# A change to a kernel

A Trainium2 kernel in raw Bass. Each change is traced through the code before it is run; then its result is given, and at the end why.

## The inputs

From the reference program:

~~~python
D_MODEL = 1024
BATCH = 1
SEQ = 256
DEPTH = 2
CHUNK = 64
N_A_LAYERS = max(1, DEPTH // 2)
N_B_LAYERS = DEPTH - N_A_LAYERS
N_HEADS = 16
HEAD_DIM = D_MODEL // N_HEADS
Q_BLOCK = 128
CONV_K = 31
N_EXPERTS = 16
N_GROUPS = 4
EXPERTS_PER_GROUP = N_EXPERTS // N_GROUPS
TOP_K = 2
D_EXPERT = D_MODEL
MOE_BLOCK = 256
ALPHA = (2.0 * DEPTH) ** 0.25
BETA = (8.0 * DEPTH) ** -0.25
LN_EPS = 1e-5
kernel_name = "yoco_conformer_fox_grouped_moe_deepnorm"
_drawn_inputs = setup_inputs
def setup_inputs(seed: int = 0) -> dict:
    key = jax.random.key(seed)
    ks = jax.random.split(key, 32)
    D, H, F, E = D_MODEL, N_HEADS, D_EXPERT, N_EXPERTS
    f32 = jnp.float32
    def nrm(i, shape, scale):
        return jax.random.normal(ks[i], shape, f32) * scale
    w_kvf = jnp.concatenate([
        nrm(20, (D, D), D ** -0.5),
        nrm(21, (D, D), BETA * D ** -0.5),
        nrm(22, (D, H), 0.1 * D ** -0.5)], axis=1)
    return {
        "x": nrm(0, (BATCH, SEQ, D), 1.0),
        "c": nrm(1, (BATCH, D), 1.0),
        "w_ada": nrm(2, (DEPTH, D, 6 * D), 0.1 * D ** -0.5),
        "b_ada": nrm(3, (DEPTH, 6 * D), 0.01),
        "ln_mix_g": 1.0 + nrm(4, (DEPTH, D), 0.02),
        "ln_mix_b": nrm(5, (DEPTH, D), 0.02),
        "ln_ffn_g": 1.0 + nrm(6, (DEPTH, D), 0.02),
        "ln_ffn_b": nrm(7, (DEPTH, D), 0.02),
        "w_pw1": nrm(8, (N_A_LAYERS, D, 2 * D), D ** -0.5),
        "b_pw1": nrm(9, (N_A_LAYERS, 2 * D), 0.01),
        "w_dw": nrm(10, (N_A_LAYERS, CONV_K, 1, D), CONV_K ** -0.5),
        "b_dw": nrm(11, (N_A_LAYERS, D), 0.01),
        "conv_ln_g": 1.0 + nrm(12, (N_A_LAYERS, D), 0.02),
        "conv_ln_b": nrm(13, (N_A_LAYERS, D), 0.02),
        "w_pw2": nrm(14, (N_A_LAYERS, D, D), BETA * D ** -0.5),
        "b_pw2": nrm(15, (N_A_LAYERS, D), 0.01),
        "w_ada_kv": nrm(16, (D, 2 * D), 0.1 * D ** -0.5),
        "b_ada_kv": nrm(17, (2 * D,), 0.01),
        "w_kvf": w_kvf,
        "b_f": 1.0 + 4.0 * jax.random.uniform(ks[23], (H,), f32),
        "w_q": nrm(24, (N_B_LAYERS, D, D), D ** -0.5),
        "w_o": nrm(25, (N_B_LAYERS, D, D), BETA * D ** -0.5),
        "router_w": nrm(26, (D, E), D ** -0.5),
        "router_b": nrm(27, (E,), 0.01),
        "w_gate": nrm(28, (DEPTH, E, D, F), D ** -0.5),
        "w_up": nrm(29, (DEPTH, E, D, F), D ** -0.5),
        "w_down": nrm(30, (DEPTH, E, F, D), BETA * F ** -0.5),
    }
def setup_inputs(seed=0):
    import zlib
    import numpy as np
    out = dict(_drawn_inputs(seed))
    spreads = {}
    factors = {'b_pw1': 3.617, 'conv_ln_g': 3.615, 'b_ada_kv': 4.046}
    for name, (base, spread) in spreads.items():
        noise = np.random.default_rng([zlib.crc32(name.encode()), seed]).standard_normal(out[name].shape)
        drawn = base * np.exp(spread * noise) if base else spread * noise
        out[name] = __import__('jax').numpy.asarray(drawn.astype(out[name].dtype))
    for name, factor in factors.items():
        out[name] = (out[name] * factor).astype(out[name].dtype)
    return out
~~~

## The kernel

This version passes the check below. Parts that the changes do not touch are left out, as marked.

~~~python
# ... lines 1 to 3 stand in the diff
from concourse import mybir
F32 = mybir.dt.float32
I32 = mybir.dt.int32
ALU = mybir.AluOpType
ACT = mybir.ActivationFunctionType
# ... lines 9 to 16 stand in the diff
def trunk_kernel(nc, x, c, w_ada, b_ada, ln_mix_g, ln_mix_b, ln_ffn_g, ln_ffn_b,
                 w_pw1, b_pw1, w_dw, b_dw, conv_ln_g, conv_ln_b, w_pw2, b_pw2,
                 w_ada_kv, b_ada_kv, w_kvf, b_f, w_q, w_o,
                 router_w, router_b, w_gate, w_up, w_down, out):
    DEPTH, E, D, F = w_gate.shape
    SEQ = x.shape[1]
# ... lines 23 to 26 left out
    TT = SEQ // P
    KD = D // P
    KH = KD // 2
    HALF = D // 2
# ... lines 31 to 38 stand in the diff
    SHIFTED = SEQ + 4 * (FOURS - 1)
    ADA_G = 4
# ... lines 41 to 47 left out
    L_MOE0 = L_ADA1_G0 + ADA_G
    L_ADA1_G1 = L_MOE0 + 6 * E
    L_WK = L_ADA1_G1 + ADA_G
    L_WV = L_WK + 2
    L_WQ = L_WV + 2
# ... lines 53 to 61 stand in the diff
        return w.rearrange("(h p k) f -> h p k f", h=2, p=P)
    wide_ada = [[w_ada[l, :, g * 2048:(g + 1) * 2048].rearrange("(p j k) f -> j p k f", j=ADA_G, k=2)
# ... lines 64 to 72 left out
    gate_h = w_gate.rearrange("l e (h p k) f -> (l e) h p k f", h=2, p=P)
    up_h = w_up.rearrange("l e (h p k) f -> (l e) h p k f", h=2, p=P)
    down_h = w_down.rearrange("l e (h p k) f -> (l e) h p k f", h=2, p=P)
    ctx = ExitStack()
    with ctx:
        def sb(name, shape, dt=F32):
# ... lines 79 to 89 stand in the diff
        colv = sb("colv", [P, KD, NROWS])
# ... lines 91 to 96 left out
        ident = sb("ident", [P, P])
        before = sb("before", [P, P])
        upto = sb("upto", [P, P])
# ... lines 100 to 106 stand in the diff
        eps = sb("eps", [P, 1])
# ... lines 108 to 118 left out
        r_w = sb("r_w", [P, TT, E])
# ... lines 120 to 126 stand in the diff
        def part(n, **kw):
# ... lines 128 to 141 stand in the diff
        colrows = part(D)
        brow = part(D)
        SG = part(2 * SEQ, to="p (b t) -> p b t", b=2)
        crstd = part(SEQ)
        taps4 = CV[:, KD - 1, :].rearrange("p (g k m) -> p g k m", g=4, k=KD)
        at[0] = 0
# ... lines 148 to 153 left out
        nfc = part(SEQ)
        hflat = hs[:, :, :].rearrange("p t d -> p (t d)")
        PR = hflat[:, 0:1152].rearrange("p (b n) -> p b n", b=3)
        PRT = hflat[:, 1152:1920].rearrange("p (b n) -> p b n", b=2)
        at[0] = 3 * KD * SEQ
# ... lines 159 to 166 stand in the diff
        c_in = sem("c_in")
# ... lines 168 to 189 left out
        spread_used = sem("spread_used")
        h_ready = sem("h_ready")
# ... lines 192 to 208 left out
        logits_done = sem("logits_done")
# ... lines 210 to 213 left out
        routed = sem("routed")
        G_built = sem("G_built")
        GW_built = sem("GW_built")
        X_summed = sem("X_summed")
# ... lines 218 to 224 stand in the diff
        hhT_copied = sem("hhT_copied")
        GW_turned = sem("GW_turned")
        GWT_copied = sem("GWT_copied")
        down_done = sem("down_done")
        yb_copied = sem("yb_copied")
# ... lines 230 to 271 left out
        SPREADS0 = 10
# ... lines 273 to 287 stand in the diff
            def load_pair(index, w):
# ... lines 289 to 301 stand in the diff
            load_wide(L_ADA0_G1, wide_ada[0][1])
# ... lines 303 to 315 left out
        def _(pool):
# ... lines 317 to 319 left out
            pool.memset(ident[:, :], 0.0).then_inc(consts, 1)
            pool.memset(before[:, :], 1.0).then_inc(consts, 1)
            pool.memset(upto[:, :], 1.0).then_inc(consts, 1)
            pool.memset(cmask[:, :], 0.0).then_inc(consts, 1)
            pool.memset(ones[:, :], 1.0).then_inc(consts, 1)
# ... lines 325 to 332 stand in the diff
            pool.wait_ge(consts, 10)
            pool.affine_select(out=ident[:, :], in_=ident[:, :], compare_op=ALU.not_equal, fill=1.0, base=0,
                               pattern=[[1, P]], channel_multiplier=-1).then_inc(consts, 1)
            pool.affine_select(out=before[:, :], in_=before[:, :], compare_op=ALU.is_gt, fill=0.0, base=0,
                               pattern=[[1, P]], channel_multiplier=-1).then_inc(consts, 1)
            pool.affine_select(out=upto[:, :], in_=upto[:, :], compare_op=ALU.is_ge, fill=0.0, base=0,
                               pattern=[[1, P]], channel_multiplier=-1).then_inc(consts, 1)
# ... lines 340 to 354 left out
            for h in range(2):
                pool.dma_start(wf[:, KH * h:KH * (h + 1), :],
                              w_kvf[HALF * h:HALF * (h + 1), 2 * D:2 * D + HEADS].rearrange("(p k) e -> p k e", p=P)).then_inc(router_in, 16)
# ... lines 358 to 360 left out
            for i, f in enumerate(CONV_PE):
                if i >= 2:
                    pool.wait_ge(shift_used, 4 * (i - 1))
                for q in range(4):
# ... lines 365 to 373 stand in the diff
                for q in range(4):
                    src = w.rearrange("(g q n) -> q g n", g=n, q=4)[q:q + 1]
                    act.dma_start(tile[32 * q:32 * q + 1, :, :], src).then_inc(signal, 16)
            for t in range(TT):
                act.dma_start(xs[:, t, :], x[0, t * P:(t + 1) * P, :]).then_inc(x_in, 16)
# ... lines 379 to 398 left out
            def layer_norm_root():
                act.wait_ge(y_ready, norms[0] // TT + 1)
                for t in range(TT):
                    act.activation(hs[:, t, :], PS[:, 2 * t:2 * t + 2, :].rearrange("p b n -> p (b n)"),
                                   ACT.Copy).then_inc(y_read, 1)
# ... lines 404 to 407 left out
            def moe(l):
# ... lines 409 to 442 stand in the diff
            for f in range(KD):
# ... lines 444 to 510 left out
            for t in range(TT):
                act.wait_ge(x_done, t + 1)
                act.dma_start(out[0, t * P:(t + 1) * P, :], xs[:, t, :]).then_inc(out_done, 16)
            act.wait_ge(out_done, 16 * TT)
# ... lines 515 to 527 stand in the diff
                    ins.then_inc(half_free, owed[0])
                    owed[0] = 0
            def ada_load(index, j, bank):
                arrived(index + j)
                for kk in range(2):
# ... lines 533 to 547 left out
            spreads = [0]
# ... lines 549 to 559 left out
            def spread_mod(tile, v):
                def row(i):
                    q = 2 * (v % 2) + i
                    return 32 * q, tile[32 * q:32 * q + 1, v // 2, :]
                spread_row(row)
# ... lines 565 to 573 stand in the diff
                for b in range(4):
# ... lines 575 to 581 stand in the diff
            def project(index, banks, done=None, chunk_ready=None):
                for h in range(2):
                    arrived(index + h)
                    for kk in range(KH):
# ... lines 586 to 600 left out
            def project_T(index, banks, done):
                for h in range(2):
                    arrived(index + h)
                    for kk in range(KH):
                        k = KH * h + kk
                        for f in range(KD):
                            last = pe.matmul(PS[:, banks + f // 2, (f % 2) * SEQ:(f % 2 + 1) * SEQ],
                                             quarter(index + h, kk, KH)[:, f * P:(f + 1) * P], hT[:, k, :],
                                             start=(k == 0 and f % 2 == 0), stop=(k == KD - 1),
                                             skip_group_check=True)
# ... lines 611 to 624 left out
            def moe(index, l):
# ... lines 626 to 649 left out
                if l == 0:
# ... lines 651 to 767 stand in the diff
                last.then_inc(y_ready, 1)
            n_pe = ctx.enter_context(pe.register("blocks_pe"))
            pe.reg_mov(n_pe, 0)
            pe.wait_ge(consts, CONSTS)
# ... lines 772 to 780 left out
            for q in range(4):
                for s in range(4):
                    of_shift = colv[:, :, s:TAPS:4]
                    last = pe.matmul(PS[32 * s:32 * s + 32, 1, 64 * q:64 * (q + 1)].rearrange("p (k m) -> p k m", k=KD)[:, :, 0:of_shift.shape[2]],
                                     ident[:, 32 * q:32 * q + 32], of_shift, start=True, stop=True,
                                     tile_position=(0, 32 * s), skip_group_check=True)
# ... lines 787 to 952 left out
        def _(dve):
            chain = [0]
            def link(ins):
                chain[0] += 1
                ins.then_inc(dchain, 1)
                dve.wait_ge(dchain, chain[0])
            turned, adas, spreads, norms, ys = [0], [0], [0], [0], [0]
# ... lines 960 to 970 left out
            def spread_banks():
                n = spreads[0]
                dve.wait_ge(spread, n + 1)
                spreads[0] += 1
                b = 4 + 2 * (n % 2)
                return PS[:, b:b + 2, :].rearrange("p b n -> p (b n)")
            def with_row(dst, src, op, done=None):
                row = spread_banks()
                for t in range(TT):
                    last = dve.tensor_tensor(dst[:, t, :], src[:, t, :], row, op)
                    if done is not None:
                        last.then_inc(done, 1)
                if done is not None:
                    return
# ... lines 985 to 994 stand in the diff
            hn = [0]
            def close_sublayer(ada_next=None, done=None):
                ys[0] += 1
                row = spread_banks()
# ... lines 999 to 1029 left out
            def moe(l):
# ... lines 1031 to 1056 left out
                link(dve.tensor_tensor(r_wn[:, :, 0:E], r_w[:, :, :], r_s[:, :].unsqueeze(2).to_broadcast([P, TT, E]), ALU.mult))
                dve.wait_ge(pos_done, l + 1)
                dve.wait_ge(sel_ready, l + 1)
                link(dve.scalar_tensor_tensor(out=r_pos[:, :, 0:E],
# ... lines 1061 to 1068 stand in the diff
                link(dve.tensor_scalar(blocks_i[:, :], r_n[:, :], 1.0, None, ALU.max))
# ... lines 1070 to 1123 stand in the diff
            dve.wait_ge(c_acted, 1)
            dve.tensor_copy(crep[:, :, :], cact[:, :].unsqueeze(2).to_broadcast([P, KD, 32])).then_inc(c_spread, 1)
# ... lines 1126 to 1139 left out
            for step, f, *taps in DVE_STEPS:
# ... lines 1141 to 1146 left out
                first, count = taps
                first = (first,) if isinstance(first, int) else first
                for i in range(count):
                    for fc, j0 in zip(f, first):
# ... lines 1151 to 1155 left out
                        else:
                            dve.wait_ge(dchain, tap_done[fc])
                            ins = dve.scalar_tensor_tensor(out=CV[:, fc, :], in0=U[:, fc, j:j + SEQ],
# ... lines 1159 to 1238 left out
def kernel(**inputs):
# ... lines 1240 to 1245 left out
    for name in _INS:
        a = _np.ascontiguousarray(inputs[name])
        arrays[f"in_{name}_dram"] = a
        args.append(nc.dram_tensor(f"in_{name}_dram", a.shape, _mybir.dt.from_np(a.dtype), kind="ExternalInput").ap())
    shape = arrays["in_x_dram"].shape
    args.append(nc.dram_tensor("out_0_dram", shape, _mybir.dt.float32, kind="ExternalOutput").ap())
# ... lines 1252 to 1254 left out
~~~

## The check

Each version is built for the chip and then run in the instruction-level simulator with its race detector on. The run must end, and the outputs must be finite and agree with the reference within bounds. A version can fail by a data race, a semaphore race, a deadlock, NaN or inf, wrong values, a read of memory that it has not written, or a refusal by the build. The simulator fills memory that was never written with NaN and refuses most reads of bytes that still belong to an earlier tile. The race detector takes semaphore waits and drains, with what follows from them, as order. Queue order serves between TensorE's matmuls and transposes, except in the row-tile case below; on another engine it does not order a compute instruction's write after an earlier compute instruction's read, whatever the distance. It also counts as data races, when nothing orders them, two engines on one PSUM bank and 32-partition quadrant, reads included; two matmuls from different row tiles of one tiling mode into one bank and quadrant; and two Pool instructions in which different Q7 cores both read or both write the same 16 partitions, the cores being counted from each operand's start partition. A wait on an engine's compute instruction covers its earlier compute instructions. Most reads of SBUF or PSUM bytes last written under another tensor's name are refused, padding included.

## Change 1, to the kernel above

~~~diff
--- before.py
+++ after.py
@@ -1,3 +1,4 @@
+import collections
 import math
 from contextlib import ExitStack
 import concourse.bass as bass
@@ -9,8 +10,8 @@
 AX = mybir.AxisListType
 P = 128
 BANK = 512
-SLOTS = 32
-STRIPS = 4
+SMALL = 32
+LARGE = 64
 RING = 8
 MASKED = -1e30
 LN_EPS = 1e-5
@@ -31,8 +32,7 @@
     PAD = TAPS - 1
     ALPHA = (2.0 * DEPTH) ** 0.25
     assert (D, F, TT, HD, E, DEPTH) == (1024, 1024, 2, 64, GROUPS * PER, 2)
-    QUART = D // STRIPS
-    assert HALF == BANK and SLOTS * STRIPS == P
+    assert HALF == BANK and LARGE == 2 * SMALL and 2 * LARGE == P
     ROW_BA, ROW_BB, ROW_BDW, ROW_LNG, ROW_LNB = range(TAPS, TAPS + 5)
     NROWS = TAPS + 5
     FOURS = (TAPS + 3) // 4
@@ -53,9 +53,25 @@
     L_ADA1_G2 = L_WQ + 2
     L_WO = L_ADA1_G2 + ADA_G
     L_MOE1 = L_WO + 2
-    UNROLL = 4
-    TURN = 6 * UNROLL
-    assert TURN % RING == 0 and E % UNROLL == 0
+    LOADS = L_MOE1 + 6 * E
+    EXTRA = 0
+    home, earlier, visit, opens = [], [], [], {}
+    waiting, last_in, visits = collections.deque(range(RING)), {}, collections.Counter()
+    for i in range(LOADS):
+        l = next((l for l, first in enumerate((L_MOE0, L_MOE1)) if first <= i < first + 6 * E), None)
+        if l is not None and i == (L_MOE0, L_MOE1)[l] + RING:
+            for s in range(RING, RING + EXTRA):
+                waiting.appendleft(s)
+                opens[i + s - RING] = l
+        if l is None:
+            waiting = collections.deque(s for s in waiting if s < RING)
+        s = waiting.popleft()
+        waiting.append(s)
+        home.append(s)
+        earlier.append(None if i in opens else last_in.get(s))
+        last_in[s] = i
+        visits[s] += 1
+        visit.append(visits[s])
     def halves(w):
         return w.rearrange("(h k p) f -> h p k f", h=2, p=P)
     def long_halves(w):
@@ -79,11 +95,13 @@
             return ctx.enter_context(nc.sbuf_tensor(name, shape, dt))
         def sem(name):
             return ctx.enter_context(nc.semaphore(name))
+        def slot(index):
+            return ring[:, home[index], :] if home[index] < RING else spare
         ring = sb("ring", [P, RING, KH * D])
         xs = sb("xs", [P, TT, D])
         hs = sb("hs", [P, TT, D])
-        hT = sb("hT", [P, KD, SEQ])
-        work = sb("work", [P, 7168])
+        work = sb("work", [P, 7168 + KD * SEQ])
+        hT = work[:, 7168:7168 + KD * SEQ].rearrange("p (k t) -> p k t", k=KD)
         modv = [sb(f"modv{l}", [P, 3, BANK]) for l in range(DEPTH)]
         modkv = sb("modkv", [P, 1, BANK])
         lnrows = sb("lnrows", [P, D])
@@ -100,7 +118,7 @@
         ones = sb("ones", [P, P])
         ones_d = sb("ones_d", [P, P])
         lane = sb("lane", [P, 32])
-        slot1 = sb("slot1", [P, SEQ + SLOTS])
+        slot1 = sb("slot1", [P, SMALL + SEQ + LARGE])
         cmask = sb("cmask", [P, P])
         plus1 = sb("plus1", [P, 3])
         later = sb("later", [P, 2 * GROUPS, PER])
@@ -120,7 +138,7 @@
         r_pos = sb("r_pos", [P, TT, E + 1])
         r_wn = sb("r_wn", [P, TT, E + 1])
         r_s = sb("r_s", [P, TT])
-        r_over = sb("r_over", [1, E, SEQ // SLOTS])
+        r_over = work[0:1, 4900:4900 + E * (SEQ // SMALL)].rearrange("o (e m) -> o e m", e=E)
         r_n = sb("r_n", [1, E])
         blocks_i = sb("blocks_i", [1, E], I32)
         at = [0]
@@ -128,14 +146,16 @@
             a = work[:, at[0]:at[0] + n]
             at[0] += n
             return a.rearrange(kw["to"], **{k: v for k, v in kw.items() if k != "to"}) if kw else a
-        Xg = part(QUART)
-        XT = part(QUART, to="p (c s) -> p c s", c=2)
+        Xg = part(BANK)
+        XT = part(KH * P, to="p (k c) -> p k c", k=KH)
         hh = part(BANK)
-        hhT = part(KH * 2 * SLOTS, to="p (c s) -> p c s", c=KH)
+        hhT = part(KH * P)
         yb = part(BANK)
-        G = part(TT * SLOTS, to="p (t s) -> p t s", t=TT)
-        GW = part(TT * P, to="p (t r s) -> p t r s", t=TT, r=STRIPS)
+        G = part(TT * LARGE, to="p (t s) -> p t s", t=TT)
+        GW = part(TT * P, to="p (t c) -> p t c", t=TT)
         GWT = part(SEQ)
+        assert at[0] <= 7168 + KD * SEQ - EXTRA * KH * D
+        spare = work[:, 7168 + KD * SEQ - KH * D:7168 + KD * SEQ]
         at[0] = 0
         U = part(KD * (SEQ + PAD + 1), to="p (k t) -> p k t", k=KD)
         CV = part(KD * SEQ, to="p (k t) -> p k t", k=KD)
@@ -159,8 +179,9 @@
         ltok, fq, rmax, nmax, rsum, rinv = (part(TT * HEADS, to="p (t h) -> p t h", t=TT) for _ in range(6))
         PS = ctx.enter_context(nc.psum_tensor("PS", [P, 8, BANK], F32))
         B_GATE, B_UP, B_Y, B_M = 4, 5, 6, 7
-        GU_BANK, X_BANK, GWT_BANK, HT_BANK, DOWN_BANK = 4, 5, 6, 7, 4
-        landed = [sem(f"landed{i}") for i in range(RING)]
+        GATE_BANK, UP_BANK, X_BANK, HT_BANK = 4, 5, 6, 7
+        GWT_BANK, DOWN_BANK = GATE_BANK, UP_BANK
+        landed = [sem(f"landed{i}") for i in range(RING + EXTRA)]
         half_free = sem("half_free")
         consts = sem("consts")
         colrows_in = sem("colrows_in")
@@ -218,7 +239,10 @@
         X_copied = sem("X_copied")
         X_turned = sem("X_turned")
         XT_copied = sem("XT_copied")
+        gate_done = sem("gate_done")
+        half_done = sem("half_done")
         gate_up_done = sem("gate_up_done")
+        half_down = sem("half_down")
         sil_ready = sem("sil_ready")
         hh_ready = sem("hh_ready")
         hh_turned = sem("hh_turned")
@@ -273,15 +297,13 @@
         block = ctx.enter_context(nc.Block())
         @block.sync
         def _(sp):
-            def load(index, source, turn=0):
-                if isinstance(turn, int):
-                    if index + 1 > RING:
-                        sp.wait_ge(half_free, index + 1 - RING)
-                else:
-                    sp.wait_ge(half_free, turn + (index + 1 - RING))
-                n = source.shape[-2]
-                sp.dma_start(ring[:, index % RING, :].rearrange("p (k f) -> p k f", k=n),
-                             source).then_inc(landed[index % RING], 16)
+            def load(index, source):
+                if index in opens:
+                    sp.wait_ge(logits_done, opens[index] + 1)
+                elif earlier[index] is not None:
+                    sp.wait_ge(half_free, earlier[index] + 1)
+                sp.dma_start(slot(index).rearrange("p (k f) -> p k f", k=source.shape[1]),
+                             source).then_inc(landed[home[index]], 16)
             def load_wide(index, w):
                 for j in range(ADA_G):
                     load(index + j, w[j])
@@ -289,13 +311,10 @@
                 for h in range(2):
                     load(index + h, w[h])
             def load_experts(index, l):
-                with sp.Fori(0, E // UNROLL) as turn:
-                    for i in range(UNROLL):
-                        e = turn * UNROLL + (l * E + i)
-                        for m, (w, h) in enumerate(((gate_h, 0), (up_h, 0), (gate_h, 1), (up_h, 1),
-                                                    (down_h, 0), (down_h, 1))):
-                            load(index + 6 * i + m,
-                                 w[bass.ds(e, 1), h].rearrange("o p k f -> (o p) k f"), turn * TURN)
+                for e in range(E):
+                    for m, (w, h) in enumerate(((gate_h, 0), (up_h, 0), (gate_h, 1), (up_h, 1),
+                                                (down_h, 0), (down_h, 1))):
+                        load(index + 6 * e + m, w[l * E + e, h])
             sp.dma_start(cact[:, :], c.rearrange("o (p k) -> (o p) k", p=P)).then_inc(c_in, 16)
             load_wide(L_ADA0_G0, wide_ada[0][0])
             load_wide(L_PW1, wide_pw1)
@@ -325,8 +344,8 @@
             pool.memset(ones_d[:, :], 1.0 / D).then_inc(consts, 1)
             pool.memset(plus1[:, :], 1.0).then_inc(consts, 1)
             pool.memset(eps[:, :], LN_EPS).then_inc(consts, 1)
-            slot1i = hflat[:, 0:SEQ + SLOTS].bitcast(I32)
-            pool.iota(slot1i, [[1, SEQ + SLOTS]], base=1 - SLOTS, channel_multiplier=0).then_inc(consts, 1)
+            slot1i = hflat[:, 0:SMALL + SEQ + LARGE].bitcast(I32)
+            pool.iota(slot1i, [[1, SMALL + SEQ + LARGE]], base=1 - SMALL, channel_multiplier=0).then_inc(consts, 1)
             for v in range(PER):
                 last = pool.memset(later[:, :, v:v + 1], float(PER - 1 - v))
             last.then_inc(consts, 1)
@@ -365,9 +384,21 @@
                     last = pool.tensor_tensor(stacks(i)[:, q], lane[:, :].unsqueeze(1).to_broadcast([P, FOURS, 32]),
                                               taps4[:, q, f, :].unsqueeze(2).to_broadcast([P, FOURS, 32]), ALU.mult)
                 last.then_inc(stack_ready, 1)
+            passes = ctx.enter_context(pool.register("passes_pool"))
+            pool.reg_mov(passes, 0)
+            def free_tiles(l):
+                pool.wait_ge(routed, l + 1)
+                with pool.Fori(0, E) as e:
+                    blocks = pool.value_load(blocks_i[0:1, bass.ds(e, 1)], min_val=1, max_val=SEQ // SMALL)
+                    pool.reg_add(passes, passes, (blocks + 1) // 2)
+                    for signal, tiles in ((half_done, 2), (gate_up_done, 2), (half_down, 1), (down_done, 1)):
+                        pool.wait_ge(signal, passes)
+                        pool.sem_inc(half_free, tiles)
+            free_tiles(0)
             pool.wait_ge(spread_used, SPREADS0)
             for r, w in enumerate((ln_mix_g, ln_mix_b, ln_ffn_g, ln_ffn_b)):
                 pool.dma_start(lnrows[32 * r:32 * r + 1, :], w[1:2, :]).then_inc(rows_in[1], 16)
+            free_tiles(1)
         @block.scalar
         def _(act):
             def load_bias(tile, w, n, signal):
@@ -409,34 +440,37 @@
                 act.wait_ge(lmax_ready, l + 1)
                 act.activation(r_ex[:, :, :], r_ex[:, :, :], ACT.Exp).then_inc(lexp_ready, 1)
                 def take_x(n):
-                    act.wait_ge(X_summed, n)
-                    act.activation(Xg, PS[:, X_BANK, 0:QUART], ACT.Copy).then_inc(X_copied, 1)
-                def gate(n):
-                    act.wait_ge(gate_up_done, n)
-                    act.activation(hh[64:P, :], PS[0:64, GU_BANK, :], ACT.Silu).then_inc(sil_ready, 1)
-                def take_result(n):
+                    act.wait_ge(X_summed, n + l)
+                    act.activation(Xg, PS[:, X_BANK, :], ACT.Copy).then_inc(X_copied, 1)
+                def large():
+                    n = act.snap(n_act) + 1
+                    act.wait_ge(gate_done, n)
+                    act.activation(hh, PS[:, GATE_BANK, :], ACT.Silu).then_inc(sil_ready, 1)
+                    take_x(n + 1)
                     act.wait_ge(hh_turned, n)
-                    act.activation(hhT.rearrange("p c s -> p (c s)"), PS[:, HT_BANK, 0:KH * 2 * SLOTS],
-                                   ACT.Copy).then_inc(hhT_copied, 1)
+                    act.activation(hhT, PS[:, HT_BANK, :], ACT.Copy).then_inc(hhT_copied, 1)
                     act.wait_ge(down_done, n)
                     act.activation(yb, PS[:, DOWN_BANK, :], ACT.Copy).then_inc(yb_copied, 1)
+                    act.reg_add(n_act, n_act, 1)
+                def small():
+                    n = act.snap(n_act) + 1
+                    act.wait_ge(gate_up_done, n)
+                    act.activation(hh[64:P, :], PS[0:64, GATE_BANK, :], ACT.Silu).then_inc(sil_ready, 1)
+                    take_x(n + 1)
+                    act.wait_ge(hh_turned, n)
+                    act.activation(hhT[:, 0:KH * LARGE], PS[:, HT_BANK, 0:KH * LARGE], ACT.Copy).then_inc(hhT_copied, 1)
+                    act.wait_ge(down_done, n)
+                    act.activation(yb, PS[:, DOWN_BANK, :], ACT.Copy).then_inc(yb_copied, 1)
+                    act.reg_add(n_act, n_act, 1)
                 act.wait_ge(routed, l + 1)
                 take_x(act.snap(n_act) + 1)
                 with act.Fori(0, E) as e:
-                    blocks = act.value_load(blocks_i[0:1, bass.ds(e, 1)], min_val=1, max_val=SEQ // SLOTS)
+                    blocks = act.value_load(blocks_i[0:1, bass.ds(e, 1)], min_val=1, max_val=SEQ // SMALL)
                     with act.If(blocks > 1):
-                        with act.Fori(0, blocks - 1):
-                            n = act.snap(n_act) + 1
-                            gate(n)
-                            take_x(n + 1)
-                            take_result(n)
-                            act.reg_add(n_act, n_act, 1)
-                    n = act.snap(n_act) + 1
-                    gate(n)
-                    with act.If(e < E - 1):
-                        take_x(n + 1)
-                    take_result(n)
-                    act.reg_add(n_act, n_act, 1)
+                        with act.Fori(0, blocks // 2):
+                            large()
+                    with act.If(blocks % 2 > 0):
+                        small()
             n_act = ctx.enter_context(act.register("blocks_act"))
             act.reg_mov(n_act, 0)
             copy_hT()
@@ -515,13 +549,9 @@
         @block.tensor
         def _(pe):
             def quarter(index, k, n):
-                return ring[:, index % RING, :].rearrange("p (k f) -> p k f", k=n)[:, k, :]
-            def arrived(index, turn=None):
-                rounds = index // RING
-                if turn is None:
-                    pe.wait_ge(landed[index % RING], 16 * (rounds + 1))
-                else:
-                    pe.wait_ge(landed[index % RING], turn * (16 * TURN // RING) + 16 * (rounds + 1))
+                return slot(index).rearrange("p (k f) -> p k f", k=n)[:, k, :]
+            def arrived(index):
+                pe.wait_ge(landed[home[index]], 16 * visit[index])
             owed = [0]
             def behind(ins):
                 if owed[0]:
@@ -565,9 +595,6 @@
             def spread_ln(r):
                 spread_row(lambda i: (32 * r, lnrows[32 * r:32 * r + 1, i * BANK:(i + 1) * BANK]))
             hs_turned = [0]
-            hs_by_chunk = hs[:, :, :].rearrange("s t (h p k) -> s t h k p", h=2, k=KH)
-            def hs_chunk(t, h, k):
-                return hs_by_chunk[:, t, h, k, :]
             def turn_h():
                 n = hs_turned[0]
                 pe.wait_ge(h_ready, 2 * n + 2)
@@ -575,7 +602,7 @@
                     for k in (2 * b, 2 * b + 1):
                         for t in range(TT):
                             last = pe.transpose(PS[:, b, (k % 2) * SEQ + t * P:(k % 2) * SEQ + (t + 1) * P],
-                                                hs_chunk(t, k // KH, k % KH), ident[:, :])
+                                                hs[:, t, k * P:(k + 1) * P], ident[:, :])
                     last.then_inc(h_turned, 1)
                 hs_turned[0] += 1
                 pe.wait_ge(hT_copied, 4 * (n + 1))
@@ -651,117 +678,124 @@
                     zero_sums()
                     pe.wait_ge(ada_added, 5)
                 def sum_x(n):
-                    pe.wait_ge(G_built, n)
+                    pe.wait_ge(G_built, n + l)
                     for t in range(TT):
-                        for q in range(STRIPS):
-                            chunks = hs_by_chunk[:, t, q // 2, 2 * (q % 2):2 * (q % 2) + 2, :]
-                            last = pe.matmul(PS[SLOTS * q:SLOTS * (q + 1), X_BANK, 0:QUART], G[:, t, :],
-                                             chunks, start=(t == 0),
-                                             stop=(t == TT - 1), tile_position=(0, SLOTS * q),
-                                             skip_group_check=True)
+                        for h in range(2):
+                            last = pe.matmul(PS[LARGE * h:LARGE * (h + 1), X_BANK, :], G[:, t, :],
+                                             hs[:, t, h * HALF:(h + 1) * HALF], start=(t == 0), stop=(t == TT - 1),
+                                             tile_position=(0, LARGE * h), skip_group_check=True)
                     last.then_inc(X_summed, 1)
                 def turn_x(n):
-                    pe.wait_ge(X_copied, n)
-                    for cc in range(2):
-                        last = pe.transpose(PS[:, X_BANK, QUART + cc * P:QUART + (cc + 1) * P],
-                                            Xg[:, cc * P:(cc + 1) * P], ident[:, :])
+                    pe.wait_ge(X_copied, n + l)
+                    for kk in range(KH):
+                        last = pe.transpose(PS[:, X_BANK, kk * P:(kk + 1) * P], Xg[:, kk * P:(kk + 1) * P], ident[:, :])
                     last.then_inc(X_turned, 1)
-                def gate_up(n, load, turn, frees):
-                    pe.wait_ge(XT_copied, n)
-                    for h in range(2):
-                        arrived(load + 2 * h, turn)
-                        arrived(load + 2 * h + 1, turn)
-                        for kk in range(KH):
-                            q, cc = 2 * h + kk // 2, kk % 2
-                            for strip in range(STRIPS):
-                                half = strip % 2
-                                last = pe.matmul(PS[SLOTS * strip:SLOTS * (strip + 1), GU_BANK, :],
-                                                 XT[:, cc, SLOTS * q:SLOTS * (q + 1)],
-                                                 quarter(load + 2 * h + strip // 2, kk, KH)[:, half * BANK:(half + 1) * BANK],
-                                                 start=(h == 0 and kk == 0), stop=(h == 1 and kk == KH - 1),
-                                                 tile_position=(0, SLOTS * strip), skip_group_check=True)
-                        if h == 0 and frees:
-                            last.then_inc(half_free, 2)
-                    last.then_inc(gate_up_done, 1)
-                def turn_gw_await_hh(n, frees):
+                def turn_gw(n):
                     pe.wait_ge(GW_built, n)
                     for t in range(TT):
-                        if t == TT - 1:
-                            pe.wait_ge(hh_ready, n)
-                        last = pe.transpose(PS[:, GWT_BANK, t * P:(t + 1) * P],
-                                            GW[:, t, :, :].rearrange("p r s -> p (r s)"), ident[:, :])
-                        if frees and t == 0:
-                            last.then_inc(half_free, 2)
+                        last = pe.transpose(PS[:, GWT_BANK, t * P:(t + 1) * P], GW[:, t, :], ident[:, :])
                     last.then_inc(GW_turned, 1)
-                def turn_hh(n):
+                def combine(n):
+                    pe.wait_ge(yb_copied, n + l + 1)
+                    pe.wait_ge(GWT_copied, n + l + 1)
+                    for t in range(TT):
+                        for h in range(2):
+                            pe.matmul(PS[:, 2 * t + h, :], GWT[LARGE * h:LARGE * (h + 1), t * P:(t + 1) * P],
+                                      yb[LARGE * h:LARGE * (h + 1), :], start=False, stop=False,
+                                      skip_group_check=True)
+                def columns(tile, k, half):
+                    return quarter(tile, k, KH)[:, half * BANK:(half + 1) * BANK]
+                def large(load):
+                    n = pe.snap(n_pe) + 1
+                    def product(tile, h, bank, signal):
+                        arrived(tile)
+                        for kk in range(KH):
+                            for half in range(2):
+                                last = pe.matmul(PS[LARGE * half:LARGE * (half + 1), bank, :],
+                                                 XT[:, kk, LARGE * h:LARGE * (h + 1)], columns(tile, kk, half),
+                                                 start=(h == 0 and kk == 0), stop=(h == 1 and kk == KH - 1),
+                                                 tile_position=(0, LARGE * half), skip_group_check=True)
+                        if signal is not None:
+                            last.then_inc(signal, 1)
+                    pe.wait_ge(XT_copied, n + l)
+                    product(load, 0, GATE_BANK, None)
+                    combine(n - 1)
+                    product(load + 1, 0, UP_BANK, half_done)
+                    product(load + 2, 1, GATE_BANK, gate_done)
+                    product(load + 3, 1, UP_BANK, gate_up_done)
+                    sum_x(n + 1)
+                    pe.wait_ge(hh_ready, n)
                     for cc in range(KH):
-                        last = pe.transpose(PS[:, HT_BANK, cc * 2 * SLOTS:(cc + 1) * 2 * SLOTS],
+                        last = pe.transpose(PS[:, HT_BANK, cc * P:(cc + 1) * P],
+                                            hh.rearrange("s (p k) -> s k p", k=KH)[:, cc, :], ident[:, :])
+                    last.then_inc(hh_turned, 1)
+                    turn_gw(n)
+                    turn_x(n + 1)
+                    pe.wait_ge(hhT_copied, n)
+                    for h in range(2):
+                        arrived(load + 4 + h)
+                        for kk in range(KH):
+                            for half in range(2):
+                                last = pe.matmul(PS[LARGE * half:LARGE * (half + 1), DOWN_BANK, :],
+                                                 hhT[:, kk * P + LARGE * h:kk * P + LARGE * (h + 1)],
+                                                 columns(load + 4 + h, kk, half),
+                                                 start=(h == 0 and kk == 0), stop=(h == 1 and kk == KH - 1),
+                                                 tile_position=(0, LARGE * half), skip_group_check=True)
+                        last.then_inc((half_down, down_done)[h], 1)
+                    pe.wait_ge(GWT_copied, n + l + 1)
+                    pe.reg_add(n_pe, n_pe, 1)
+                def small(load):
+                    n = pe.snap(n_pe) + 1
+                    pe.wait_ge(XT_copied, n + l)
+                    for h in range(2):
+                        arrived(load + 2 * h)
+                        arrived(load + 2 * h + 1)
+                        for kk in range(KH):
+                            for strip in range(4):
+                                last = pe.matmul(PS[SMALL * strip:SMALL * (strip + 1), GATE_BANK, :],
+                                                 XT[:, kk, LARGE * h:LARGE * h + SMALL],
+                                                 columns(load + 2 * h + strip // 2, kk, strip % 2),
+                                                 start=(h == 0 and kk == 0), stop=(h == 1 and kk == KH - 1),
+                                                 tile_position=(0, SMALL * strip), skip_group_check=True)
+                                if h == 1 and kk == strip == 0:
+                                    last.then_inc(gate_done, 1)
+                        last.then_inc((half_done, gate_up_done)[h], 1)
+                        if h == 0:
+                            combine(n - 1)
+                    sum_x(n + 1)
+                    pe.wait_ge(hh_ready, n)
+                    turn_gw(n)
+                    for cc in range(KH):
+                        last = pe.transpose(PS[:, HT_BANK, cc * LARGE:(cc + 1) * LARGE],
                                             hh[64:P, :].rearrange("s (p k) -> s k p", k=KH)[:, cc, :], ident[64:P, 64:P])
                     last.then_inc(hh_turned, 1)
-                def down(n, load, turn, frees):
+                    turn_x(n + 1)
                     pe.wait_ge(hhT_copied, n)
                     for h in range(2):
-                        arrived(load + 4 + h, turn)
+                        arrived(load + 4 + h)
                         for kk in range(KH):
                             for half in range(2):
                                 strip = 2 * half + kk % 2
-                                last = pe.matmul(PS[SLOTS * strip:SLOTS * (strip + 1), DOWN_BANK, :],
-                                                 hhT[:, kk, SLOTS * h:SLOTS * (h + 1)],
-                                                 quarter(load + 4 + h, kk, KH)[:, half * BANK:(half + 1) * BANK],
+                                last = pe.matmul(PS[SMALL * strip:SMALL * (strip + 1), DOWN_BANK, :],
+                                                 hhT[:, kk * LARGE + SMALL * h:kk * LARGE + SMALL * (h + 1)],
+                                                 columns(load + 4 + h, kk, half),
                                                  start=(h == 0 and kk < 2), stop=(h == 1 and kk >= KH - 2),
-                                                 tile_position=(0, SLOTS * strip), skip_group_check=True)
-                        if h == 0 and frees:
-                            last.then_inc(half_free, 1)
-                    last.then_inc(down_done, 1)
-                def combine(n, frees):
-                    pe.wait_ge(yb_copied, n)
-                    pe.wait_ge(GWT_copied, n)
-                    for t in range(TT):
-                        for q in range(2):
-                            last = pe.matmul(PS[:, 2 * t + q, :],
-                                             GWT[64 * q:64 * (q + 1), t * P:(t + 1) * P],
-                                             yb[64 * q:64 * (q + 1), :], start=False, stop=False,
-                                             skip_group_check=True)
-                            if frees and t == q == 0:
-                                last.then_inc(half_free, 1)
-                def expert(load, turn, blocks, closes_turn):
-                    with pe.If(blocks > 1):
-                        with pe.Fori(0, blocks - 1):
-                            n = pe.snap(n_pe) + 1
-                            gate_up(n, load, turn, False)
-                            sum_x(n + 1)
-                            turn_gw_await_hh(n, False)
-                            turn_hh(n)
-                            turn_x(n + 1)
-                            down(n, load, turn, False)
-                            combine(n, False)
-                            pe.reg_add(n_pe, n_pe, 1)
-                    n = pe.snap(n_pe) + 1
-                    gate_up(n, load, turn, True)
-                    if closes_turn:
-                        with pe.If(turn < E // UNROLL - 1):
-                            sum_x(n + 1)
-                    else:
-                        sum_x(n + 1)
-                    turn_gw_await_hh(n, True)
-                    turn_hh(n)
-                    if closes_turn:
-                        with pe.If(turn < E // UNROLL - 1):
-                            turn_x(n + 1)
-                    else:
-                        turn_x(n + 1)
-                    down(n, load, turn, True)
-                    combine(n, True)
+                                                 tile_position=(0, SMALL * strip), skip_group_check=True)
+                        last.then_inc((half_down, down_done)[h], 1)
+                    pe.wait_ge(GWT_copied, n + l + 1)
                     pe.reg_add(n_pe, n_pe, 1)
                 pe.wait_ge(routed, l + 1)
                 first = pe.snap(n_pe) + 1
                 sum_x(first)
                 turn_x(first)
-                with nc.Fori(0, E // UNROLL, engines=bass.OrderedEngineSet([pe.engine]), hint_back_edge=True) as turn:
-                    for i in range(UNROLL):
-                        blocks = pe.value_load(blocks_i[0:1, bass.ds(turn * UNROLL + i, 1)], min_val=1,
-                                               max_val=SEQ // SLOTS)
-                        expert(index + 6 * i, turn, blocks, i == UNROLL - 1)
+                for e in range(E):
+                    blocks = pe.value_load(blocks_i[0:1, e:e + 1], min_val=1, max_val=SEQ // SMALL)
+                    with pe.If(blocks > 1):
+                        with pe.Fori(0, blocks // 2):
+                            large(index + 6 * e)
+                    with pe.If(blocks % 2 > 0):
+                        small(index + 6 * e)
+                combine(pe.snap(n_pe))
                 for b in range(4):
                     last = pe.matmul(PS[:, b, 0:1], ident[0:1, 1:2].to_broadcast([1, P]), hs[0:1, 0, 0:1],
                                      start=False, stop=True, skip_group_check=True)
@@ -985,10 +1019,18 @@
                 last.then_inc(spread_used, 1)
                 dve.wait_ge(spread_used, spreads[0])
             def modulate():
-                with_row(hs, xs, ALU.mult)
+                def by_chunk(a):
+                    return a.rearrange("s (h p k) -> s h k p", h=2, k=KH)
+                def chunks(t):
+                    return hs[:, t, :].rearrange("s (h k p) -> s h k p", h=2, k=KH)
                 row = spread_banks()
                 for t in range(TT):
-                    dve.tensor_tensor(hs[:, t, :], hs[:, t, :], row, ALU.add).then_inc(h_ready, 1)
+                    last = dve.tensor_tensor(chunks(t), by_chunk(xs[:, t, :]), by_chunk(row), ALU.mult)
+                last.then_inc(spread_used, 1)
+                dve.wait_ge(spread_used, spreads[0])
+                row = spread_banks()
+                for t in range(TT):
+                    dve.tensor_tensor(chunks(t), chunks(t), by_chunk(row), ALU.add).then_inc(h_ready, 1)
                 hn[0] += 2
                 dve.wait_ge(h_ready, hn[0])
                 dve.sem_inc(spread_used, 1)
@@ -1061,8 +1103,8 @@
                                               in0=PS[:, B_UP, 0:TT * E].rearrange("p (t e) -> p t e", t=TT),
                                               scalar=1.0, in1=r_sel[:, :, :], op0=ALU.add, op1=ALU.mult))
                 cnt = PS[0:1, B_M, 0:E]
-                NB = SEQ // SLOTS
-                limits = slot1[0:1, SLOTS - 1:SLOTS - 1 + SEQ].rearrange("o (m s) -> o m s", s=SLOTS)[:, :, 0]
+                NB = SEQ // SMALL
+                limits = slot1[0:1, SMALL - 1:SMALL - 1 + SEQ].rearrange("o (m s) -> o m s", s=SMALL)[:, :, 0]
                 link(dve.tensor_tensor(r_over[:, :, :], cnt.unsqueeze(2).to_broadcast([1, E, NB]),
                                        limits.unsqueeze(1).to_broadcast([1, E, NB]), ALU.is_gt))
                 link(dve.tensor_reduce(r_n[:, :], r_over[:, :, :], AX.X, ALU.add))
@@ -1070,54 +1112,65 @@
                 dve.sem_inc(routed, 1)
                 if l == 0:
                     add_ada(modv[1], 0, B_Y)
-                def slots_of(end_slot):
-                    return slot1[:, bass.ds(end_slot, SLOTS)]
-                def build_G(e, end_slot):
+                def slots_of(start, n):
+                    return slot1[:, bass.ds(start + SMALL, n)]
+                def build_G(e, start):
                     for t in range(TT):
-                        last = dve.tensor_scalar(G[:, t, :], slots_of(end_slot), r_pos[:, t, bass.ds(e, 1)], None,
+                        last = dve.tensor_scalar(G[:, t, :], slots_of(start, LARGE), r_pos[:, t, bass.ds(e, 1)], None,
                                                  ALU.is_equal)
                     last.then_inc(G_built, 1)
-                def build_GW(e, end_slot):
-                    slots = slots_of(end_slot).unsqueeze(1).to_broadcast([P, STRIPS, SLOTS])
+                def build_GW(e, start, n):
+                    slots = slots_of(start, n).unsqueeze(1).to_broadcast([P, P // n, n])
                     for t in range(TT):
-                        last = dve.tensor_scalar(GW[:, t, :, :], slots, r_pos[:, t, bass.ds(e, 1)],
-                                                 r_wn[:, t, bass.ds(e, 1)], ALU.is_equal, ALU.mult)
+                        last = dve.tensor_scalar(GW[:, t, :].rearrange("p (r s) -> p r s", s=n), slots,
+                                                 r_pos[:, t, bass.ds(e, 1)], r_wn[:, t, bass.ds(e, 1)],
+                                                 ALU.is_equal, ALU.mult)
                     last.then_inc(GW_built, 1)
                 def take_xT(n):
-                    dve.wait_ge(X_turned, n)
-                    dve.tensor_copy(XT.rearrange("p c s -> p (c s)"), PS[:, X_BANK, QUART:2 * QUART]).then_inc(XT_copied, 1)
-                def times_up(n):
-                    dve.wait_ge(sil_ready, n)
-                    dve.tensor_tensor(hh[64:P, :], hh[64:P, :], PS[64:P, GU_BANK, :], ALU.mult).then_inc(hh_ready, 1)
+                    dve.wait_ge(X_turned, n + l)
+                    dve.tensor_copy(XT.rearrange("p k c -> p (k c)"), PS[:, X_BANK, :]).then_inc(XT_copied, 1)
                 def take_weights(n):
                     dve.wait_ge(GW_turned, n)
                     dve.tensor_copy(GWT, PS[:, GWT_BANK, 0:SEQ]).then_inc(GWT_copied, 1)
+                def large(e, start, next_e, next_start):
+                    n = dve.snap(n_dve) + 1
+                    build_GW(e, start, LARGE)
+                    build_G(next_e, next_start)
+                    dve.wait_ge(gate_up_done, n)
+                    dve.wait_ge(sil_ready, n)
+                    dve.tensor_tensor(hh, hh, PS[:, UP_BANK, :], ALU.mult).then_inc(hh_ready, 1)
+                    take_weights(n)
+                    take_xT(n + 1)
+                    dve.reg_add(n_dve, n_dve, 1)
+                def small(e, start):
+                    n = dve.snap(n_dve) + 1
+                    build_GW(e, start, SMALL)
+                    build_G(e + 1, 0)
+                    dve.wait_ge(sil_ready, n)
+                    dve.tensor_tensor(hh[64:P, :], hh[64:P, :], PS[64:P, GATE_BANK, :], ALU.mult).then_inc(hh_ready, 1)
+                    take_weights(n)
+                    take_xT(n + 1)
+                    dve.reg_add(n_dve, n_dve, 1)
+                dve.memset(yb, 0.0).then_inc(yb_copied, 1)
+                dve.memset(GWT, 0.0).then_inc(GWT_copied, 1)
+                link(dve.memset(r_pos[:, :, E:E + 1], 0.0))
                 dve.wait_ge(routed, l + 1)
-                build_G(0, SLOTS)
-                build_GW(0, SLOTS)
+                build_G(0, 0)
                 take_xT(dve.snap(n_dve) + 1)
                 with dve.Fori(0, E) as e:
-                    blocks = dve.value_load(blocks_i[0:1, bass.ds(e, 1)], min_val=1, max_val=SEQ // SLOTS)
+                    blocks = dve.value_load(blocks_i[0:1, bass.ds(e, 1)], min_val=1, max_val=SEQ // SMALL)
                     with dve.If(blocks > 1):
-                        with dve.Fori(0, blocks - 1) as j:
-                            n = dve.snap(n_dve) + 1
-                            build_G(e, (j + 2) * SLOTS)
-                            times_up(n)
-                            take_weights(n)
-                            take_xT(n + 1)
-                            build_GW(e, (j + 2) * SLOTS)
-                            dve.reg_add(n_dve, n_dve, 1)
-                    n = dve.snap(n_dve) + 1
-                    with dve.If(e < E - 1):
-                        build_G(e + 1, SLOTS)
-                    times_up(n)
-                    take_weights(n)
-                    with dve.If(e < E - 1):
-                        take_xT(n + 1)
-                        build_GW(e + 1, SLOTS)
-                    dve.reg_add(n_dve, n_dve, 1)
+                        with dve.Fori(0, blocks // 2) as j:
+                            dve.reg_add(more, blocks - 2 * j, -2)
+                            dve.reg_mov(more, blocks - 2 * j - 2)
+                            dve.reg_alu(more, more, 1, ALU.min)
+                            more_in = dve.snap(more, min_val=0, max_val=1)
+                            large(e, j * LARGE, e + 1 - more_in, (j + 1) * LARGE * more_in)
+                    with dve.If(blocks % 2 > 0):
+                        small(e, (blocks // 2) * LARGE)
             n_dve = ctx.enter_context(dve.register("blocks_dve"))
             dve.reg_mov(n_dve, 0)
+            more = ctx.enter_context(dve.register("more_dve"))
             dve.memset(U[:, :, 0:PAD], 0.0)
             link(dve.memset(U[:, :, PAD + SEQ:PAD + SEQ + 1], 0.0))
             dve.wait_ge(consts, CONSTS)
~~~

### Trace

1. Hunks in order.
- Constants: `SLOTS`/`STRIPS` become `SMALL`=32 and `LARGE`=64. A static table `home/earlier/visit` replaces turn arithmetic, with `EXTRA = 0`.
- Buffers: `hT` and `r_over` move into `work`, and `slot1` grows to 352 columns. `Xg`, `XT`, `hh`, `hhT`, `yb`, `G`, `GW`, `GWT` are relaid. Banks become gate 4, up 5, X 6, HT 7, GWT 4, down 5.
- Semaphores `gate_done`, `half_done`, `half_down` are new.
- SP unrolls the expert loads. Pool gains `free_tiles(l)`, which increments `half_free`.
- ACT, PE and DVE get `large`/`small` passes; `combine` is delayed by one pass. DVE `modulate` writes `hs` by chunk.

2. Ring table. With EXTRA=0 the deque cycles 0..7, so `home[i]` = i % 8, `earlier[i]` = i-8, `visit[i]` = i//8+1. For i=8 the wait is `half_free` ≥ 1 and `landed[0]` ≥ 32, the old numbers. `opens` stays empty. Expert source `w[l * E + e, h]` is [128, 4, 1024], so `source.shape[1]` is 4. This agrees with the tile.

3. Work layout. Xg 0-511, XT 512-1023, hh 1024-1535, hhT 1536-2047, yb 2048-2559, G 2560-2687, GW 2688-2943, GWT 2944-3199. `r_over` is 4900-5027 and `hT` 7168-9215: disjoint. SBUF changes only by a few hundred bytes per partition.

4. Modulation layout. Is the chunk order consistent? `hs` column h*512+k*128+p holds feature h*512+4p+k. `turn_h` takes `hs[:, t, k*P:(k+1)*P]`, the old `hs_chunk`. `sum_x` puts half h on partitions 64h.., and `turn_x` gives `XT[p, kk, 64h+slot]`, matching `gate_h` "(h p k)". The multiply is followed by the `spread_used` wait before the in-place add. Consistent.

5. Slots and bounds. `slot1` index i holds i-31, so start 0 reads 1..64. The largest symbolic start is 256: 256+32+64 = 352, exactly the width. `e + 1 - more_in` reaches 16, and `r_pos` has 17 columns; column 16 is set to 0 under `link`, so G is zero there. For blocks=3, j=0: `more`=1, next start 64, then small. For blocks=2: `more`=0, next is e+1 at 0. Correct.

6. Pass counters. Layer 0 pass 1: `combine(0)` waits `yb_copied` ≥ 1 and `GWT_copied` ≥ 1, met by the DVE memsets. Layer 1 starts with n=N0+1: it waits N0+2, from N0+1 earlier plus one memset. The X chain has N0+1 events in layer 0, so `n + l` = N0+2 is right. No deadlock: ACT does sil, then X copy, then hhT; PE needs them in that order.

7. Banks inside a pass. Does `turn_gw` writing bank 4 meet a reader? In large, ACT's Silu precedes `sil_ready`, then `hh_ready`, which PE waits. In small, DVE's read of bank 4 carries `hh_ready`. Down in bank 5 starts after `hh_ready` too. Bank 4 of the next pass follows the `GWT_copied` wait at the tail. `sum_x(n+1)` on bank 6 follows `XT_copied` n. Combine sends row tile 0 to banks 0 and 2, and row tile 64 to banks 1 and 3, so no bank gets two row tiles. These close.

8. Values. Small gates land in quadrants 0-1 and ups in 2-3; ACT writes `hh[64:P]` and DVE multiplies there. Down partial sums sit at strips 2*half+kk%2, and GW repeats 32 slots four times, so `combine` adds both partial sums. Large uses 64-slot copies twice. Correct.

9. End of a layer. The last pass now always runs `turn_x(n+1)` and DVE `take_xT(n+1)`, reading bank 6. PE then waits only `hhT_copied` and `GWT_copied`, both able to come before that read completes; the removed code skipped the read through `dve.If(e < E - 1)`. Does PE next write bank 6? `b = 4 + 2 * (n % 2)` gives banks 6-7 for an odd spread. If each layer-0 sublayer takes five (SPREADS0 = 10), the closing row of MoE 0 is n=7, banks 6-7. The waits in `spread_row` are left out, so this is a possible bank race, not settled.

10. Who increments `half_free`? Before, only PE did: experts through `last.then_inc(half_free, ...)`, other tiles partly through `ins.then_inc(half_free, owed[0])`. Now Pool does `pool.wait_ge(signal, passes)` then `pool.sem_inc(half_free, tiles)` for experts, while PE keeps its own increments for the rest. Is the hand-over ordered?
Entering MoE 0: Pool's first increment follows `half_done`, which follows PE's earlier instructions. This side closes.
Leaving it: let M = L_MOE0+96 = L_ADA1_G1. The last expert owns tiles M-6..M-1. Pool brings the count to M-4 at `half_done`, M-2 at `gate_up_done`, M-1 at `half_down`, M at `down_done`. SP loads ADA1_G1 tile j once `half_free` ≥ M+j-7, that is M-7..M-4, so all four can land with Pool's last three increments outstanding. PE waits for nothing from Pool on the tail shown: `GWT_copied`, `combine`, `y_ready`. It can then consume those tiles and increment `half_free` itself.

11. Consequence. SP's load of M+4 (L_WK is M+4) waits `half_free` ≥ M-3. From M-4 that value can be reached by Pool's increment at `gate_up_done` or by PE's for an ADA1_G1 tile. Data stay safe, because PE has finished the expert in either case, but the wait can be met by different, mutually unordered increments. Could a chain order Pool first? Pool's later row DMA feeds `rows_in[1]`, but only after `spread_used` reaches 10, and the landed tiles need only M-4. No shown line makes PE's increment follow Pool's last ones.

12. `blocks_i`. Pool's reads for layer 0 precede the increments that later loads need, so DVE's layer 1 rewrite comes after them, subject to the same ambiguity.

13. Weighing: arithmetic, slots, banks within a pass and counters all close. Two places stay open at the end of an expert layer: the unordered Pool and PE increments of `half_free`, following from printed lines, and the extra bank 6 read, depending on unseen waits. The forecast is a semaphore race on `half_free`, with the bank conflict as the alternative.

Verdict before the run: it fails with a semaphore race (chance of passing: 38 in 100).

### Result

The version failed with a data race.

~~~text
PsumBankConflict: PSUM bank conflict (core 0): PE WRITE(PS) and the earlier DVE READ(PS) both use PSUM bank 6, partitions 0-31, and nothing orders them: the earlier instruction is DVE instruction #385 and engine PE is only synchronized with DVE instructions through #384.
Prior Instruction I-9700 : DVE TensorCopy wait:S[X_turned]>=R[DVE_tmp_9697] out=[dt.float32@work_set+512:[[9216, 128], [1, 512]]] in=[dt.float32@PS_set+3072:[[4096, 128], [1, 512]]]  update:S[XT_copied]++1
Current Instruction I-5038 :  PE Matmult wait:S[spread_used]>=6 out=[dt.float32@PS_set+3072:[[4096, 128], [1, 512]]] in=[dt.float32@modv0_set+99328:[[1536, 1], [1, 512]], dt.float32@ones_set+8192:[[128, 1], [1, 128]]] start_tensor_calc=True stop_tensor_calc=True tile_size=(32, 128) tile_position=(64, 0) 
~~~

## Trying a fix

Step 9: DVE #385 is the extra `take_xT(n + 1)`, which reads bank 6; PE's spread matmul with `spread_used` >= 6 knows only #384. PE must await `XT_copied` N+l+1. Steps 10-11's `half_free` hand-over is likewise unordered, so Pool must signal PE after `free_tiles`.

~~~diff
--- before.py
+++ after.py
@@ -244,4 +244,5 @@
         gate_up_done = sem("gate_up_done")
         half_down = sem("half_down")
+        tiles_freed = sem("tiles_freed")
         sil_ready = sem("sil_ready")
         hh_ready = sem("hh_ready")
@@ -395,4 +396,5 @@
                         pool.wait_ge(signal, passes)
                         pool.sem_inc(half_free, tiles)
+                pool.sem_inc(tiles_freed, 1)
             free_tiles(0)
             pool.wait_ge(spread_used, SPREADS0)
@@ -797,4 +799,6 @@
                         small(index + 6 * e)
                 combine(pe.snap(n_pe))
+                pe.wait_ge(XT_copied, pe.snap(n_pe) + l + 1)
+                pe.wait_ge(tiles_freed, l + 1)
                 for b in range(4):
                     last = pe.matmul(PS[:, b, 0:1], ident[0:1, 1:2].to_broadcast([1, P]), hs[0:1, 0, 0:1],
~~~

DVE copies once before the expert loop and once per pass, giving N0+1 and then N+2 `XT_copied` events; both counts are met before PE's new wait. Pool needs only signals PE has already sent, so `tiles_freed` should not deadlock, and later PE increments follow Pool's. An increment of `half_free` still owed by PE across the expert layer, or a fault in the unseen attention code, remains possible. Passing is more likely than not. Chance of passing: 77 in 100.

The patched version passed the check.

The run confirms that the failing pair is gone and that `tiles_freed` does not deadlock; not run on a chip. It does not show that the `half_free` hand-over needed mending. "both counts are met before PE's new wait" is false: the copy may be outstanding, so PE waits. "only signals PE has already sent" omits `routed` and `spread_used`. PE now waits for that copy and for Pool's last increments. After layer 1 no load follows (`LOADS = L_MOE1 + 6 * E`), so there the `tiles_freed` wait protects no wait of SP.

## Why change 1 failed

The deciding rule is the check's: two engines on one PSUM bank and quadrant need an order. The Trainium skill's PSUM page agrees: a TensorE write and a VectorE read there at once raise `PSUM_COLLISION` and can corrupt data. Before the change, `with dve.If(e < E - 1):` and PE's `If(turn < E // UNROLL - 1)` skipped the surplus copy and the transposes it reads. A chip has the hazard too. The down matmuls probably hide it most times (not run).

The trace in hindsight. Step 9 found the exact pair, bank and n=7, then left it "a possible bank race, not settled" because the waits in `spread_row` are not printed. Printed lines make the race the likelier reading; the message settles it. The DVE part of `moe` ends with `take_xT`, and `close_sublayer` begins with `spread_banks`, which does `dve.wait_ge(spread, n + 1)` and so waits for PE's write. If nothing else stands between the two, every `spread_used` increment before that write is older than the copy.

Step 9's "only `hhT_copied` and `GWT_copied`" leaves out the `yb_copied` wait in the closing `combine`; that signal is ACT's and does not follow the DVE copy, so the race stands.

Step 13 ranked the race below `half_free`. The mixed Pool and PE increments of steps 10 and 11 are in the failing code, but no run reports them. The patched version orders PE's later increments after Pool's through `tiles_freed`. The data stay safe, but step 11's reason is partly false: at Pool's increment for `gate_up_done` PE need not have finished the expert, only its gate and up products. Tiles M-4 and M-3, which that increment frees, have then been read.

Step 7's "no bank gets two row tiles" holds for `combine` inside a pass, but not at the end of the layer: the closing `ident[0:1, 1:2]` matmul also writes banks 1 and 3 from row 0. Its row tile size differs from the 64-row combine, and the patched version keeps it.

To carry over. When a pipelined loop loses its last-trip guard, list the surplus prefetch's PSUM accesses and check that the next access by another engine to each bank and quadrant is ordered after them. A wait on that access, or on a later compute instruction of its engine, gives that order; a wait on the instruction before it does not.
